# A change to a kernel

A Trainium2 kernel in raw Bass. Each change is traced through the code before it is run; then its result is given, and at the end why.

## The inputs

From the reference program:

~~~python
D_MODEL = 1024
BATCH = 1
SEQ = 512
DEPTH = 2
CHUNK = 64
Q_BLOCK = 128
HEAD_DIM = 64
ROPE_THETA = 10000.0
EPS = 1e-6
A_HEADS = 8
A_LAT = 128
IDX_HEADS = 4
IDX_DIM = 64
TOPK_MAX = 256
B_HEADS = 4
B_VDIM = 2 * HEAD_DIM
C_GROUPS = 8
C_WIDTH = C_GROUPS * HEAD_DIM
SGU_BLOCK = 128
D_WIDTH = 512
CONV_W = 31
D_FF = 2816
PLE_DIM = 256
EVEN_SIZES = (A_HEADS * HEAD_DIM, HEAD_DIM, A_LAT, IDX_HEADS * IDX_DIM, IDX_DIM, IDX_HEADS,
              B_HEADS * 2 * HEAD_DIM, B_HEADS * 2 * HEAD_DIM, B_HEADS * B_VDIM)
EVEN_IN = sum(EVEN_SIZES)
EVEN_OUT = A_HEADS * HEAD_DIM + B_HEADS * B_VDIM
ODD_IN = 2 * C_WIDTH + 2 * D_WIDTH
ODD_OUT = C_WIDTH + D_WIDTH
N_EVEN = (DEPTH + 1) // 2
N_ODD = DEPTH // 2
_first_inputs = first_inputs
_narrow_inputs = first_inputs
EXPAND = 2
D_INNER = EXPAND * D_MODEL
N_MEM = 256
NEG = -1e30
BIG = 1e30
POOL_WINDOWS = (2, 4, 8, 16)
POOL_WIDTH = 3 * D_INNER // 8
POOL_GROUP = POOL_WIDTH // len(POOL_WINDOWS)
RET_HEADS = 4
def setup_inputs(seed=0):
    out = dict(first_inputs(seed))
    for name, value in second_inputs(seed + 1).items():
        if name != "x":
            out[name + "_2"] = value
    return out
def setup_inputs(seed=0):
    import zlib
    import numpy as np
    out = dict(_drawn_inputs(seed))
    spreads = {}
    factors = {'ple_g': 3.066,
     'mem_2': 8.0,
     'norm_g_2': 8.0,
     'mem_norm_g_2': 8.0,
     'rel_bias_2': 200.0,
     'ev_w_in_2': 8.0,
     'ev_pool_w_2': 8.0,
     'ev_pool_scale_2': 8.0,
     'ev_w_mem_kv_2': 8.0,
     'ev_w_out_2': 8.0,
     'od_w_in_2': 8.0,
     'od_cmp_pe_2': 8.0,
     'od_cmp_w1_2': 8.0,
     'od_cmp_b1_2': 168.401,
     'od_cmp_w2_2': 8.0,
     'od_w_mem_kv_2': 8.0,
     'od_w_out_2': 8.0}
    for name, (base, spread) in spreads.items():
        noise = np.random.default_rng([zlib.crc32(name.encode()), seed]).standard_normal(out[name].shape)
        drawn = base * np.exp(spread * noise) if base else spread * noise
        out[name] = __import__('jax').numpy.asarray(drawn.astype(out[name].dtype))
    for name, factor in factors.items():
        out[name] = (out[name] * factor).astype(out[name].dtype)
    return out
~~~

## The kernel

This version passes the check below. Parts that the changes do not touch are left out, as marked.

~~~python
from contextlib import ExitStack
import numpy as np
import concourse.bass as bass
from concourse import mybir
from concourse.alu_op_type import AluOpType as ALU
F32 = mybir.dt.float32
F32R = mybir.dt.float32r
I32 = mybir.dt.int32
ACT = mybir.ActivationFunctionType
P = 128
SEQ = 512
TT = SEQ // P
# ... lines 13 to 15 left out
FT = DFF // P
EPS = 1e-6
BIG = 1e30
# ... lines 19 to 23 left out
RET_H, RET_DV = 4, 192
# ... lines 25 to 39 left out
def constant_pack():
# ... lines 41 to 49 left out
    out["chunkmask"] = np.where((y[None, :] >= 448) & (p[:, None] < 64), f(BIG), f(0)).astype(f)
# ... lines 51 to 68 left out
    return np.concatenate(out, axis=1).astype(np.float32)
# ... lines 70 to 103 left out
KEYS_BEGUN = 2
# ... lines 105 to 164 left out
        at, _ = STREAM_AT[stage]
# ... lines 166 to 202 left out
def lay_vectors(inputs):
    out = np.zeros((P, VEC_TOTAL), np.float32)
    for name, arr, idx, w in VEC:
        at, n = VEC_AT[name]
        a = inputs[arr] if idx is None else inputs[arr][idx]
# ... lines 208 to 213 left out
    at = VEC_AT["conv_w"][0]
    out[:, at:at + 124] = inputs["d_conv_w"][0].reshape(31, 4, P).transpose(2, 1, 0).reshape(P, 124)
    at = VEC_AT["lams"][0]
    for j, arr in enumerate(("b_lam_q1", "b_lam_k1", "b_lam_q2", "b_lam_k2")):
        out[0:64, at + j] = inputs[arr][0]
    at = VEC_AT["cmp_b1"][0]
    out[:, at:at + 4] = inputs["od_cmp_b1_2"][0].reshape(4, P).T
    at = VEC_AT["cmp_pe"][0]
# ... lines 222 to 225 left out
        self.handle, self.base = handle, 0
    def at(self, n):
        return self.base + n
    def token(self, n=0):
        return self.handle, self.base + n
    def advance(self, n):
        self.base += n
# ... lines 233 to 240 left out
class Core:
    def __init__(self, nc, ctx, dram):
# ... lines 243 to 257 left out
        self.vec = sb("vec", [P, VEC_TOTAL])
        self.arena_n = (nc.sbuf_top - nc.sbuf_base) // 4 - 8
        self.arena = sb("arena", [P, self.arena_n])
        self.ps = ctx.enter_context(nc.psum_tensor("ps", [P, 8, SEQ], F32))
        names = ("product_done", "evacuated", "squares_done", "pairs_done", "sum_done", "root_done", "vec_chain",
# ... lines 263 to 269 stand in the diff
                 "proj_part", "proj_read", "rope_swapped", "rope_added", "roped", "factor_ready", "lifted", "lift_copied", "sub_squared", "sub_summed",
                 "sub_rooted", "sub_inverted", "sub_spread", "sub_made", "sub_applied")
        self.s = {n: Signal(ctx.enter_context(nc.semaphore(n))) for n in names}
        self.slab_loaded = [ctx.enter_context(nc.semaphore(f"slab_loaded{i}")) for i in range(RING)]
        self.x_loaded = [ctx.enter_context(nc.semaphore(f"x_loaded{i}")) for i in range(4)]
        self.aux = Signal(ctx.enter_context(nc.semaphore("aux_loaded")))
        self.stored = Signal(ctx.enter_context(nc.semaphore("stored")))
# ... lines 277 to 281 left out
        self.bank_read = [None] * 8
# ... lines 283 to 288 left out
    def at(self, off, *shape):
        n = int(np.prod(shape))
        assert off + n <= self.arena_n, (off, shape, self.arena_n)
        a = self.arena[:, off:off + n]
        if len(shape) == 2:
            a = a.rearrange("p (a b) -> p a b", b=shape[1])
        elif len(shape) == 3:
            a = a.rearrange("p (a b c) -> p a b c", b=shape[1], c=shape[2])
        return a
    def bank(self, pe, b):
        if self.bank_read[b]:
            pe.wait_ge(*self.bank_read[b])
# ... lines 301 to 310 left out
    def slabs_end(self, signal, values):
        self.slab_end += [(signal.handle, v) for v in values]
    def slabs_upto(self, sp, upto):
        while self.loaded < min(NSLAB, upto):
# ... lines 315 to 319 left out
    def stream(self, sp, end=None):
        for token in self.early_after:
# ... lines 322 to 326 left out
        for dst, src, signal in self.late:
            sp.wait_ge(self.stored.handle, self.stored.at(0))
            sp.dma_start(dst, src).then_inc(signal.handle, 16)
        self.early, self.early_after, self.late = [], [], []
    def high(self, act, upto):
        while self.highs < min(NSLAB, upto):
# ... lines 333 to 347 left out
    def lows_upto(self, pool, upto):
        while self.lows < min(NSLAB, upto):
# ... lines 350 to 375 left out
def start(k, cos, sin):
# ... lines 377 to 385 left out
    negated, product, copied = s["frev_negated"], s["frev_made"], s["frev_copied"]
    dots, lam_sum, lam_exp = s["lam_dots"], s["lam_sum"], s["lam_exp"]
    def tables(dve):
# ... lines 389 to 391 left out
        nc.vector.memset(tab[32:33, :], BIG).then_inc(negated.handle, 1)
# ... lines 393 to 399 left out
    def copy(act):
        for j in range(2):
            act.wait_ge(product.handle, j + 1)
            nc.scalar.copy(frev[0:NSA_H, j * SEQ:(j + 1) * SEQ], k.ps[0:NSA_H, 6 + j, :]).then_inc(copied.handle, 1)
# ... lines 404 to 407 left out
        k.bank_read[6] = lam_exp.handle, 1
# ... lines 409 to 415 left out
    def store(sp):
        sp.wait_ge(copied.handle, 2)
        sp.dma_start(k.dram["frev"], frev[0:NSA_H, :]).then_inc(k.stored.handle, 16)
        sp.wait_ge(k.stored.handle, k.stored.at(16))
        for p in range(0, P, P // COPIES):
            k.slabs_upto(sp, k.loaded + 1)
            sp.dma_start(k.dram["frev_copies"][p:p + P // COPIES],
                         bass.AP(k.dram["frev"].tensor, 0, [[0, P // COPIES], [FREV, NSA_H],
                                                            [1, TURN]])).then_inc(k.stored.handle, 16)
    with Stage(nc) as block:
        @block.sync
        def _(sp):
            sp.dma_start(k.vec[:, :], k.dram["vec"]).then_inc(s["vec_loaded"].handle, 16)
# ... lines 429 to 432 left out
            sp.dma_start(k.cst[:, :], k.dram["cst"]).then_inc(s["cst_loaded"].handle, 16)
# ... lines 434 to 438 left out
        def _(act):
            act.wait_ge(s["vec_loaded"].handle, 16)
# ... lines 441 to 452 left out
    aside = Aside(pe={4: reverse, 6: lam_product}, act={5: copy, 7: lam_power}, dve={2: tables, 8: lam}, sync=store)
# ... lines 454 to 456 left out
        self.handle, self.base = signal.handle, signal.base
        signal.advance(n)
    def at(self, n):
        return self.base + n
    def token(self, n):
        return self.handle, self.base + n
class Sums:
    def __init__(self, k):
# ... lines 465 to 468 left out
        self.squared, self.added, self.summed, self.rooted, self.inverted = (
            Reserved(s[n], count) for n, count in (("feed_squared", KT), ("feed_added", KT - 1), ("feed_summed", 1),
# ... lines 471 to 484 left out
    def total(self, pe, bank):
        k = self.k
        pe.wait_ge(k.s["cst_loaded"].handle, 16)
# ... lines 488 to 490 left out
        k.bank_read[bank] = self.rooted.token(1)
    def sqrt(self, act, bank):
        k = self.k
        act.wait_ge(self.summed.handle, self.summed.at(1))
        if k.s["inverted"].base:
            act.wait_ge(*k.s["inverted"].token())
        k.nc.scalar.activation(self.root, k.ps[:, bank, :], ACT.Sqrt, bias=k.c("eps"),
                               scale=1.0 / D).then_inc(self.rooted.handle, 1)
    def invert(self, dve):
        k = self.k
        dve.wait_ge(self.rooted.handle, self.rooted.at(1))
        k.nc.vector.reciprocal(k.inv[:, :], self.root).then_inc(self.inverted.handle, 1)
        dve.wait_ge(self.inverted.handle, self.inverted.at(1))
class Closing(Sums):
    def __init__(self, k, off):
# ... lines 506 to 508 left out
        self.squared, self.added, self.summed, self.rooted, self.inverted = (
            Reserved(s[n], count) for n, count in (("feed_squared", KT), ("feed_added", 3), ("feed_summed", 1),
# ... lines 511 to 520 left out
    def pairs(self, pool):
# ... lines 522 to 550 left out
    def over_partitions(self, pe):
# ... lines 552 to 557 left out
        ins.then_inc(self.inverted.handle, 1)
# ... lines 559 to 581 left out
    def first_two(self, pe, slabs, done, bank=0, chunk=1):
# ... lines 583 to 602 left out
class MeanSquare:
    def __init__(self, k, src, n=SEQ, inv=None, written=False):
        self.k, self.src, self.n, self.written, self.bank = k, src, n, written, 0
# ... lines 606 to 608 left out
        self.squared, self.paired, self.summed, self.rooted = (k.s[n] for n in ("squares_done", "pairs_done", "sum_done",
                                                                               "root_done"))
        self.inverted = k.s["inverted"]
    def act(self, act):
# ... lines 613 to 621 left out
        if self.inverted.base:
            act.wait_ge(*self.inverted.token())
# ... lines 624 to 633 left out
    def pe(self, pe):
        k, n = self.k, self.n
        for j in range(KT // 2):
            pe.wait_ge(self.paired.handle, self.paired.at(j + 1))
            if j == 0:
                k.bank(pe, self.bank)
            k.nc.tensor.matmul(k.ps[:, self.bank, 0:n], k.c("ones"), self.pair[:, j % 2, 0:n], start=(j == 0),
                               stop=(j == KT // 2 - 1)).then_inc(self.summed.handle, 1)
    def dve(self, dve):
        dve.wait_ge(self.rooted.handle, self.rooted.at(1))
        self.k.nc.vector.reciprocal(self.inv, self.root[:, 0:self.n]).then_inc(self.inverted.handle, 1)
        dve.wait_ge(*self.inverted.token(1))
# ... lines 646 to 652 left out
        self.k.bank_read[self.bank] = self.rooted.token()
# ... lines 654 to 824 left out
    for u, token in enumerate(tokens):
# ... lines 826 to 896 left out
        self.n, self.bank = len(heights), bank
# ... lines 898 to 933 left out
    def pe(self, pe, bank_free=None):
        k = self.k
        for i, w in enumerate(self.heights):
            hi, lo = k.slab(pe, self.first + i, P)
            pe.wait_ge(self.los.handle, self.los.at(i + 1))
            for m in range(KT):
                b = (self.bank + m) % 8
                if i == 0:
                    (bank_free or k.bank)(pe, b)
                ins = k.product(k.ps[:, b, :], (hi[0:w, m, :], lo[0:w, m, :]),
                                (k.r_hi[0:w, i % 2, :], k.r_lo[0:w, i % 2, :]), i == 0, i == self.n - 1)
                if i == self.n - 1:
                    ins.then_inc(self.done.handle, 1)
            if i < self.n - 1:
                ins.then_inc(self.part.handle, 1)
        if self.square:
            self.square.pe(pe)
    def dve(self, dve, begun=0):
# ... lines 952 to 986 left out
def rows_add(k, stage, x, heights, scale, bank=0, feed=None, sums=None):
# ... lines 988 to 1016 left out
    def pe(self, pe):
        k = self.k
        w = [k.slab(pe, self.first + i, P) for i in range(2)]
        pe.wait_ge(self.low.handle, self.low.at(2))
        for m in range(KT):
            b = 6 + m % 2
            if m < 2:
                k.bank(pe, b)
            else:
                pe.wait_ge(self.read.handle, self.read.at(m - 1))
            for i, (hi, lo) in enumerate(w):
                ins = k.product(k.ps[:, b, :], (hi[:, m, :], lo[:, m, :]), (k.r_hi[:, i, :], k.r_lo[:, i, :]), i == 0, i == 1)
            ins.then_inc(self.done.handle, 1)
# ... lines 1030 to 1039 left out
def ffn(k, name, layer, feed, rotary=None, projection=None, aside=None, following=None, chunk=1, base=0):
# ... lines 1041 to 1046 left out
    def at(f):
        return first + 2 * f + (2 if projection and f > PROJECT_AFTER else 0)
# ... lines 1049 to 1054 left out
    with Stage(nc) as block:
# ... lines 1056 to 1064 left out
        def _(pe):
# ... lines 1066 to 1082 left out
            def bank_free(pe, b):
# ... lines 1084 to 1088 left out
                else:
                    last = max(f for f in range(FT) if f % 3 == (b - base) // 2)
                    pe.wait_ge(up_scaled.handle, up_scaled.at(last + 1))
# ... lines 1092 to 1227 left out
        self.first, self.last, self.dst, self.clamp, self.steps = first, last, dst, clamp, steps
        self.w = key.shape[-1]
def attention(k, units, scratch, background=(), after=(), in_place=True):
# ... lines 1231 to 1233 left out
    pt = k.at(scratch + 2560, 2, SEQ)
# ... lines 1235 to 1238 left out
    scored, biased, expd = s["scores_done"], s["biased"], s["exp_done"]
    diag, turned, copied = s["diag_done"], s["turned"], s["turned_copied"]
    summed, stored = s["out_done"], s["out_copied"]
    group = np.cumsum([u.first for u in units]) - 1
    last_of = {int(group[i]): i for i in range(n)}
    with Stage(nc) as block:
        @block.tensor
        def _(pe):
            def scores(i):
# ... lines 1248 to 1254 left out
                nc.tensor.matmul(k.ps[:, i % 4, 0:u.w], u.q, u.key, start=True, stop=True).then_inc(scored.handle, 1)
            def turn(i):
                u = units[i]
                pe.wait_ge(diag.handle, diag.at(i + 1))
                if i >= 2:
                    pe.wait_ge(copied.handle, copied.at(i - 1))
                else:
                    k.bank(pe, 4 + i)
                for j, (rows, _) in enumerate(u.v):
                    dst, p = k.ps[0:rows, 4 + i % 2, j * P:(j + 1) * P], ex[:, i % 5, j * P:j * P + rows]
                    if in_place:
                        ins = nc.tensor.transpose(dst, p, k.c("ident"))
                    else:
                        ins = nc.tensor.matmul(dst, p, dg[:, i % 3, :], start=True, stop=True)
                ins.then_inc(turned.handle, 1)
            def values(i):
                u = units[i]
                g = int(group[i])
                pe.wait_ge(copied.handle, copied.at(i + 1))
                if u.first and g >= 2:
                    pe.wait_ge(stored.handle, stored.at(g - 1))
                elif u.first:
                    k.bank(pe, 6 + g)
                for j, (rows, v) in enumerate(u.v):
                    ins = nc.tensor.matmul(k.ps[0:v.shape[-1], 6 + g % 2, 0:P], v, pt[0:rows, i % 2, j * P:(j + 1) * P],
                                           start=(u.first and j == 0), stop=(u.last and j == len(u.v) - 1))
                ins.then_inc(summed.handle, 1)
# ... lines 1282 to 1289 left out
        def _(dve):
            def bias(i):
                u = units[i]
                dve.wait_ge(scored.handle, scored.at(i + 1))
                if i >= 5:
                    dve.wait_ge(turned.handle, turned.at(i - 4))
                nc.vector.tensor_tensor_reduce(ex[:, i % 5, 0:u.w], k.ps[:, i % 4, 0:u.w], u.bias, 1.0, 3e38,
                                               ALU.add, ALU.min, low[:, i % 5:i % 5 + 1]).then_inc(biased.handle, 1)
            def diagonal(i):
                u = units[i]
                dve.wait_ge(expd.handle, expd.at(i + 1))
# ... lines 1301 to 1303 left out
                else:
                    src, dst = k.c("ident"), dg[:, i % 3, :]
                    if i >= 3:
                        dve.wait_ge(turned.handle, turned.at(i - 2))
# ... lines 1308 to 1311 left out
                ins.then_inc(diag.handle, 1)
            def store(g):
                u = units[last_of[g]]
                dve.wait_ge(summed.handle, summed.at(last_of[g] + 1))
                e = u.v[0][1].shape[-1]
                if u.clamp:
                    ins = nc.vector.tensor_scalar(u.dst, k.ps[0:e, 6 + g % 2, 0:P], -BIG, BIG, ALU.max, ALU.min)
                else:
                    ins = nc.vector.tensor_copy(u.dst, k.ps[0:e, 6 + g % 2, 0:P])
                ins.then_inc(stored.handle, 1)
            steps = iter(background)
            needed = max(u.steps for u in units)
# ... lines 1324 to 1342 left out
        def _(act):
            def exponentials(i):
                u = units[i]
                act.wait_ge(biased.handle, biased.at(i + 1))
                nc.scalar.activation(ex[:, i % 5, 0:u.w], ex[:, i % 5, 0:u.w], ACT.Exp, bias=low[:, i % 5:i % 5 + 1],
                                     scale=-1.0, accum_out=tot[:, i % 5:i % 5 + 1]).then_inc(expd.handle, 1)
            def copy(i):
                u = units[i]
                rows, m = u.v[0][0], len(u.v)
                act.wait_ge(turned.handle, turned.at(i + 1))
                if i >= 2:
                    act.wait_ge(summed.handle, summed.at(i - 1))
                nc.scalar.copy(pt[0:rows, i % 2, 0:m * P], k.ps[0:rows, 4 + i % 2, 0:m * P]).then_inc(copied.handle, 1)
# ... lines 1356 to 1378 left out
class SplitScores:
# ... lines 1380 to 1383 left out
        self.q_high, self.q_low, self.keys_high, self.keys_low = (k.s[n] for n in ("q_high", "q_low", "keys_high", "keys_low"))
# ... lines 1385 to 1387 left out
        k, at = self.k, slice(slot * P, (slot + 1) * P)
        return (k.r_hi[:, b % 2, at], k.r_lo[:, b % 2, at]), (self.k_hi[:, chunk, 0:w], self.k_lo[:, chunk, 0:w])
    def high(self, b):
        k = self.k
        k.nc.scalar.copy(self.buffer(k.r_hi, b), self.queries[b]).then_inc(self.q_high.handle, 1)
    def low(self, dve, b):
        k = self.k
        dve.wait_ge(self.q_high.handle, self.q_high.at(b + 1))
        k.nc.vector.tensor_tensor(self.buffer(k.r_lo, b), self.queries[b], self.buffer(k.r_hi, b).bitcast(F32),
                                  ALU.subtract).then_inc(self.q_low.handle, 1)
    def ahead(self, dve, evacuated):
        nc = self.k.nc
        dve.wait_ge(*evacuated)
        for b in range(2):
            nc.vector.tensor_copy(self.buffer(self.k.r_hi, b), self.queries[b]).then_inc(self.q_high.handle, 1)
            self.low(dve, b)
            for c in range(2 * b, 2 * b + 2):
                nc.vector.tensor_copy(self.k_hi[:, c, :], self.keys[:, c, :]).then_inc(self.keys_high.handle, 1)
                dve.wait_ge(self.keys_high.handle, self.keys_high.at(c + 1))
                nc.vector.tensor_tensor(self.k_lo[:, c, :], self.keys[:, c, :], self.k_hi[:, c, :].bitcast(F32),
                                        ALU.subtract).then_inc(self.keys_low.handle, 1)
    def advance(self):
        for g, n in ((self.q_high, len(self.queries)), (self.q_low, len(self.queries)), (self.keys_high, 4), (self.keys_low, 4)):
            g.advance(n)
def group_attention(k, groups, scratch, vcmp, spread, projected, values_ready, mask_gates, split):
# ... lines 1413 to 1416 left out
    pt = k.at(scratch + 2560, 2, SEQ)
    exc = k.at(scratch + 3584, 2, P)
    low, tot, inv = (k.at(scratch + 3840 + 13 * j, 13) for j in range(3))
    scored, biased, expd = s["scores_done"], s["biased"], s["exp_done"]
    diag, turned, copied = s["diag_done"], s["turned"], s["turned_copied"]
    summed, stored = s["out_done"], s["out_copied"]
# ... lines 1423 to 1426 left out
    with Stage(nc) as block:
        @block.tensor
        def _(pe):
            def scores(i):
# ... lines 1431 to 1438 left out
                elif u.split:
                    pe.wait_ge(split.keys_low.handle, split.keys_low.at(4))
                    pe.wait_ge(split.q_low.handle, split.q_low.at(b + 1))
# ... lines 1442 to 1444 left out
                ins.then_inc(scored.handle, 1)
            def turn(i):
                b, u = units[i]
                pe.wait_ge(diag.handle, diag.at(i + 1))
                if i >= 2:
                    pe.wait_ge(copied.handle, copied.at(i - 1))
                else:
                    k.bank(pe, 4 + i)
                if isinstance(u, Four):
                    ins = nc.tensor.transpose(k.ps[:, 4 + i % 2, 0:P], exc[:, b % 2, :], k.c("ident"))
                else:
                    for j in range(len(u.v)):
                        ins = nc.tensor.transpose(k.ps[:, 4 + i % 2, j * P:(j + 1) * P], ex[:, i % 5, j * P:(j + 1) * P],
                                                  k.c("ident"))
                ins.then_inc(turned.handle, 1)
            def values(i):
                b, u = units[i]
                if i == 0:
                    pe.wait_ge(*values_ready)
                pe.wait_ge(copied.handle, copied.at(i + 1))
                if isinstance(u, Four):
                    if b >= 2:
                        pe.wait_ge(stored.handle, stored.at(b - 1))
                    else:
                        k.bank(pe, 6 + b)
                    ins = nc.tensor.matmul(k.ps[:, 6 + b % 2, :], vcmp, spread[b % 2], start=True, stop=False)
                else:
                    for j, v in enumerate(u.v):
                        ins = nc.tensor.matmul(k.ps[:, 6 + b % 2, u.slot * P:(u.slot + 1) * P], v,
                                               pt[:, i % 2, j * P:(j + 1) * P], start=False,
                                               stop=(i % per == per - 1 and j == len(u.v) - 1))
                ins.then_inc(summed.handle, 1)
# ... lines 1477 to 1485 left out
        def _(dve):
            def bias(i):
                b, u = units[i]
                dve.wait_ge(scored.handle, scored.at(i + 1))
                if i >= 5:
                    dve.wait_ge(turned.handle, turned.at(i - 4))
# ... lines 1492 to 1501 left out
            def diagonal(i):
# ... lines 1503 to 1505 left out
                dve.wait_ge(expd.handle, expd.at(i + 1))
# ... lines 1507 to 1516 left out
                ins.then_inc(diag.handle, 1)
            def store(b):
                dve.wait_ge(summed.handle, summed.at((b + 1) * per))
                src = k.ps[:, 6 + b % 2, :].rearrange("p (a b c) -> p a b c", a=2, b=2)
                nc.vector.tensor_copy(groups[b][2], src).then_inc(stored.handle, 1)
# ... lines 1522 to 1533 left out
        def _(act):
            def exponentials(i):
# ... lines 1536 to 1544 left out
                ins.then_inc(expd.handle, 1)
            def copy(i):
                b, u = units[i]
                act.wait_ge(turned.handle, turned.at(i + 1))
                if i >= 2:
                    act.wait_ge(summed.handle, summed.at(i - 1))
                if isinstance(u, Four):
                    for h in range(4):
                        rows = slice(32 * h, 32 * h + 32)
                        ins = nc.scalar.copy(spread[b % 2][rows, h * P:(h + 1) * P], k.ps[rows, 4 + i % 2, 0:P])
                else:
                    m = len(u.v) * P
                    ins = nc.scalar.copy(pt[:, i % 2, 0:m], k.ps[:, 4 + i % 2, 0:m])
                ins.then_inc(copied.handle, 1)
            for i in range(n + 3):
# ... lines 1560 to 1563 left out
                if i % per == 2 and 2 <= i // per + 1 < len(split.queries):
                    act.wait_ge(scored.handle, scored.at(i // per * per))
# ... lines 1566 to 1568 left out
    for i in range(2):
        k.bank_read[4 + (n - 1 - i) % 2] = copied.token(n - i)
        k.bank_read[6 + (len(groups) - 1 - i) % 2] = stored.token(len(groups) - i)
    for g in (scored, biased, expd, diag, turned, copied, summed):
        g.advance(n)
    stored.advance(len(groups))
# ... lines 1575 to 1608 left out
def dense_rope(k, stage, jobs, half, cos, sin, scratch, norm=None):
# ... lines 1610 to 1612 left out
    rank = {m: a for a, m in enumerate(m for m in range(n) if jobs[m][1] is not None)}
    other, turn = k.at(scratch, 2, SEQ), k.at(scratch + 1024, SEQ)
# ... lines 1615 to 1622 left out
    with Stage(nc) as block:
# ... lines 1624 to 1685 left out
        def _(dve):
            if norm:
                norm.dve(dve)
            def rope(m):
# ... lines 1690 to 1693 left out
                nc.vector.scalar_tensor_tensor(turn, other[:, m % 2, :], of, sin, ALU.mult, ALU.mult).then_inc(added.handle, 1)
                dve.wait_ge(added.handle, added.at(m + 1))
                ins = nc.vector.tensor_tensor(x, x, turn, ALU.add)
# ... lines 1697 to 1758 left out
def select_keys(k, dve, dots, cut, iw, scores, top):
# ... lines 1760 to 1774 left out
    for i in range(1, TT):
# ... lines 1776 to 1781 left out
        k.vlink(nc.vector.tensor_scalar(work, work, gone, BIG, ALU.not_equal, ALU.mult))
        yield i, w
class Pair:
    def __init__(self, i, q, key, bias, v, out, joined):
        self.i, self.q, self.key, self.bias, self.v, self.out, self.joined = i, q, key, bias, v, out, joined
        self.w = P * (i + 1)
def paired_attention(k, pairs, scratch, turned_at, gate, work, begun, lift, subln, rows):
    nc, s = k.nc, k.s
    n = len(pairs)
    ex = [k.at(scratch + 1024 * j, 2, SEQ) for j in range(3)]
    dg = [k.at(scratch + 3072 + 2 * P * j, 2, P) for j in range(2)]
    low, tot, inv = (k.at(scratch + 3584 + 6 * j, 3, 2) for j in range(3))
    pt = [k.at(at, 2, SEQ) for at in turned_at]
    scored, biased, expd, factor = s["scores_done"], s["biased"], s["exp_done"], s["factor_ready"]
    diag, turned, copied, summed, stored = (s[x] for x in ("diag_done", "turned", "turned_copied", "out_done", "out_copied"))
    weight = np.cumsum([p.i + 1 for p in pairs])
# ... lines 1798 to 1808 stand in the diff
    turns = max(max(lift_at), norm_at + 7, n + 3) + 1
    with Stage(nc) as block:
        @block.tensor
        def _(pe):
            def scores(p):
                u = pairs[p]
# ... lines 1815 to 1821 left out
                ins.then_inc(scored.handle, 1)
            def turn(p):
                u = pairs[p]
                pe.wait_ge(diag.handle, diag.at(p + 1))
                if p >= 1:
                    pe.wait_ge(copied.handle, copied.at(p))
                for j in range(2):
                    if p == 0:
                        k.bank(pe, 4 + j)
                    for t in range(u.i + 1):
                        ins = nc.tensor.matmul(k.ps[:, 4 + j, t * P:(t + 1) * P], ex[p % 3][:, j, t * P:(t + 1) * P],
                                               dg[p % 2][:, j, :], start=True, stop=True)
                ins.then_inc(turned.handle, 1)
# ... lines 1835 to 1861 stand in the diff
                u = pairs[p]
                dve.wait_ge(scored.handle, scored.at(p + 1))
                if p >= 3:
                    dve.wait_ge(turned.handle, turned.at(p - 2))
                for j in range(2):
                    nc.vector.tensor_tensor_reduce(ex[p % 3][:, j, 0:u.w], k.ps[:, 2 * (p % 2) + j, 0:u.w], u.bias, 1.0, 3e38,
                                                   ALU.add, ALU.min, low[:, p % 3, j:j + 1]).then_inc(biased.handle, 1)
            def invert(p):
                dve.wait_ge(expd.handle, expd.at(p + 1))
                ins = nc.vector.reciprocal(inv[:, p % 3, :], tot[:, p % 3, :])
# ... lines 1872 to 1893 stand in the diff
        @block.scalar
        def _(act):
            def scale(p):
                act.wait_ge(factor.handle, factor.at(p + 1))
                if p >= 2:
                    act.wait_ge(turned.handle, turned.at(p - 1))
                for j in range(2):
                    ins = nc.scalar.activation(dg[p % 2][:, j, :], gate if pairs[p].joined and j else k.c("ident"), ACT.Copy, scale=inv[:, p % 3, j:j + 1])
                ins.then_inc(diag.handle, 1)
            def exponentials(p):
                u = pairs[p]
# ... lines 1905 to 1909 left out
                ins.then_inc(expd.handle, 1)
            def copy(p):
                u = pairs[p]
                act.wait_ge(turned.handle, turned.at(p + 1))
                if p >= 2:
                    act.wait_ge(summed.handle, summed.at(p - 1))
                nc.scalar.copy(pt[p % 2][:, :, 0:u.w], k.ps[:, 4:6, 0:u.w]).then_inc(copied.handle, 1)
# ... lines 1917 to 1930 stand in the diff
                if it == n:
                    for i in range(2):
                        subln.applied_to(act, i)
                        rows.round(act, i)
                if it in lift_at:
                    lift.act(act, lift_at[it])
        @block.vector
        def _(dve):
            for i in range(2):
                rows.rest(dve, i)
    for b in range(4):
# ... lines 1942 to 1950 stand in the diff
    def __init__(self, k, uv, latent, out, loaded):
        s = k.s
        self.k, self.uv, self.latent, self.out, self.loaded = k, uv, latent, out, loaded
        self.lifted, self.copied = Reserved(s["lifted"], TT), Reserved(s["lift_copied"], TT)
    def pe(self, pe, i, ready):
        k = self.k
        pe.wait_ge(*ready)
        pe.wait_ge(*self.loaded)
        k.bank(pe, self.BANK)
        for h in range(8):
            lo = 64 * (h % 2)
            ins = k.nc.tensor.matmul(k.ps[lo:lo + 64, self.BANK, h // 2 * P:(h // 2 + 1) * P],
                                     self.uv[:, h * 64:(h + 1) * 64], self.latent(i)[:, h // 2, h % 2, :], start=True, stop=True)
        ins.then_inc(self.lifted.handle, 1)
        k.bank_read[self.BANK] = self.copied.token(i + 1)
# ... lines 1966 to 1970 left out
class SubNorm:
    BANK = 7
    def __init__(self, k, o, small, gain, work):
# ... lines 1974 to 1976 left out
        self.squared, self.summed, self.rooted, self.inverted = (
            Reserved(s[x], m) for x, m in (("sub_squared", 4), ("sub_summed", 1), ("sub_rooted", 1), ("sub_inverted", 1)))
        self.spread, self.made, self.applied = (Reserved(s[x], 4) for x in ("sub_spread", "sub_made", "sub_applied"))
        self.stored = None
    def act(self, act, it):
        k, nc = self.k, self.k.nc
        if it == 0:
            act.wait_ge(*self.stored)
# ... lines 1985 to 1991 left out
        if 2 <= it < 6:
            h = it - 2
            if h == 0:
                act.wait_ge(self.inverted.handle, self.inverted.at(1))
# ... lines 1996 to 1999 left out
    def pe(self, pe, it):
        k, nc = self.k, self.k.nc
        if it == 0:
            k.bank(pe, self.BANK)
            for h in range(4):
                pe.wait_ge(self.squared.handle, self.squared.at(h + 1))
                for t in range(TT):
                    ins = nc.tensor.matmul(k.ps[:, self.BANK, h * TT + t:h * TT + t + 1],
                                           self.work(h)[:, t // 2, t % 2, :], k.c("ones")[:, 0:1], start=True, stop=True)
            ins.then_inc(self.summed.handle, 1)
            k.bank_read[self.BANK] = self.rooted.token(1)
        if 3 <= it < 7:
            h = it - 3
            pe.wait_ge(self.spread.handle, self.spread.at(h + 1))
            k.bank(pe, self.BANK)
            nc.tensor.matmul(k.ps[:, self.BANK, :], k.c("ones"), self.work(h), start=True,
                             stop=True).then_inc(self.made.handle, 1)
            k.bank_read[self.BANK] = self.applied.token(h + 1)
    def dve(self, dve, it):
# ... lines 2019 to 2021 left out
        if it == 2:
            dve.wait_ge(self.rooted.handle, self.rooted.at(1))
            k.vlink(nc.vector.reciprocal(self.inv, self.root))
            nc.vector.scalar_tensor_tensor(self.inv, self.root, OVERFLOW, self.inv, ALU.is_lt,
                                           ALU.mult).then_inc(self.inverted.handle, 1)
# ... lines 2027 to 2033 left out
def even_mixer(k, cos, sin):
# ... lines 2035 to 2046 left out
    k.early, k.early_after = [(uv, k.dram["w_uv"])], [k.stored.token()]
# ... lines 2048 to 2057 left out
    begun = dense_t(k, "ev_t0", [322], lambda j, t, ps: nc.scalar.copy(tv[:, t, 0:322], ps), before=other_halves)
# ... lines 2059 to 2063 left out
    cut = index_dots(k, iq, ik, dots, begun[0], (roped[-1], k.stored.token()), 4)
    work = select_keys(k, nc.vector, dots, cut, iw, negmask, small[:, 8:16])
    spent = []
    def select_first(dve):
        k.vlink(nc.vector.tensor_copy(negmask[:, 0, 0:P], k.c("chunkmask")[:, SEQ - P:SEQ]))
        k.vlink(nc.vector.tensor_scalar(weighted, k.c("ident"), small[:, 5:6], None, ALU.mult))
        spent.append(sum(next(work)[1] for _ in range(5 * (TT - 1) + SELECT_FIRST)))
# ... lines 2071 to 2082 left out
    pairs = [f(i, j) for j in range(4) for f, i in ((differential, 3), (sparse, 0), (differential, 2))]
    pairs += [f(i, j) for j in range(4) for f, i in ((differential, 1), (differential, 0))]
    pairs += [sparse(i, j) for i in (1, 2, 3) for j in range(4)]
    feed = Feed(k, "ffn2_g0")
    dense = qk[:, 8:16, :].rearrange("p a (b c) -> p a b c", c=P)
    subln = SubNorm(k, o, small, k.at(ex_at + 3616, 32), lambda h: dense[:, 2 * h:2 * h + 2, 0:4:3, :])
    lift = Lift(k, uv, latents, o, uv_loaded)
    rows = Rows(k, "ev_out", o, [P] * KT,
                lambda m, ps: nc.vector.tensor_tensor(k.h[:, m, :], ps, k.h[:, m, :], ALU.add), order=EV_ROWS, feed=feed)
    paired_attention(k, pairs, ex_at, turned_at, weighted,
                     work, spent[0], lift, subln, rows)
    def tile_ready(act, i):
        if EV_ROWS[i] >= 4:
            subln.applied_to(act, EV_ROWS[i] - 4)
    rows.alone(tile_ready, begun=2)
# ... lines 2098 to 2103 left out
    summed, centred, squared, sums, rooted, used = (s["product_done"], s["dve_step"], s["squares_done"], s["sum_done"],
                                                    s["root_done"], s["dve_read"])
# ... lines 2106 to 2175 left out
def odd_mixer(k):
# ... lines 2177 to 2187 left out
    diag = k.at(18088, 31, P)
# ... lines 2189 to 2191 left out
    at = VEC_AT["conv_w"][0]
    last = 3
# ... lines 2194 to 2204 left out
    gated, convolved, copied = s["conv_gated"], s["conv_done"], s["conv_copied"]
# ... lines 2206 to 2208 left out
        ins = nc.vector.tensor_tensor(g[:, c, 30:], g[:, c, 30:], a[:, c, :], ALU.mult)
# ... lines 2210 to 2213 left out
    def convolve(dve, read):
        assert k.lows == first_slab + SPLIT
        k.low_by_vector(dve)
        for c in range(3):
# ... lines 2218 to 2230 left out
            if c == 1:
                dve.wait_ge(read.handle, read.at(2 * last + 2))
# ... lines 2233 to 2236 left out
    values = dense_t(k, "od_t", [512], lambda j, t, ps: nc.scalar.activation(vt[:, t, :], ps, ACT.Gelu_apprx_tanh))
    rooted, normed, mixed, read = s["root_done"], s["dve_step"], s["product_done"], s["dve_read"]
    summed, centred, squared, sums, lrooted, used = (s["sum_done"], s["tmp_ready"], s["conv_squared"], s["pe_step2"],
                                                     s["act_step"], s["conv_done"])
    mix_done = s["mix_done"]
# ... lines 2242 to 2248 left out
    with Stage(nc) as block:
# ... lines 2250 to 2292 left out
        def _(act):
# ... lines 2294 to 2296 left out
            nc.scalar.activation(o[:, 4 + last, :], k.ps[:, conv_bank, :], ACT.Identity,
                                 bias=k.v("conv_b", last)).then_inc(copied.handle, 1)
# ... lines 2299 to 2304 left out
            for gp in range(2):
                act.wait_ge(mix_done.handle, mix_done.at(gp + 1))
                rows.round(act, gp)
            act.wait_ge(rows.part.handle, rows.part.at(1))
            act.wait_ge(mix_done.handle, mix_done.at(3))
            rows.round(act, 2)
            k.high(act, rows.first + SPLIT)
            for c in range(4):
                act.wait_ge(used.handle, used.at(c + 1))
                nc.scalar.activation(o[:, 4 + c, :], o[:, 4 + c, :], ACT.Silu, bias=k.v("dln_b", c),
                                     scale=k.v("dln_g", c)).then_inc(s["conv_silu"].handle, 1)
        @block.vector
        def _(dve):
            def apply(gp):
# ... lines 2319 to 2328 left out
                nc.vector.tensor_tensor(o[:, gp, :], o[:, gp, :], acc[:, gp, :], ALU.mult).then_inc(mix_done.handle, 1)
            dve.wait_ge(*mixing_loaded)
            for t in range(TT):
                dve.wait_ge(*values[t])
# ... lines 2333 to 2358 left out
    k.bank_read[conv_bank] = copied.token(1)
    k.bank_read[total_bank] = centred.token(4)
    k.bank_read[square_bank] = lrooted.token(1)
# ... lines 2362 to 2368 left out
    def tile_ready(act, i):
        if OD_ROWS[i] < 4:
            act.wait_ge(mix_done.handle, mix_done.at(OD_ROWS[i] + 1))
        else:
            act.wait_ge(s["conv_silu"].handle, OD_ROWS[i] - 3)
    rows.alone(tile_ready, begun=3)
# ... lines 2375 to 2377 left out
class MemoryNorm:
    def __init__(self, k, loaded):
# ... lines 2380 to 2384 left out
        bank = 6
        squared, summed, rooted, inverted = s["mem_squared"], s["mem_summed"], s["mem_rooted"], s["mem_inverted"]
# ... lines 2387 to 2425 left out
def mem_keys_values(k, layer, ready, norm, sums):
# ... lines 2427 to 2435 left out
    begun = KEYS_BEGUN if layer == 0 else 0
# ... lines 2437 to 2541 left out
        at = 0
# ... lines 2543 to 2567 left out
    nc, done, copied = k.nc, k.s["product_done"], k.s["pool_copied"]
# ... lines 2569 to 2588 left out
        k.bank_read[m] = copied.token(m + 1)
# ... lines 2590 to 2596 left out
        self.k, self.copied = k, copied
        self.sq, self.root, self.inv = k.at(19456, 2, SEQ), k.at(22664, SEQ), k.at(23176, SEQ)
        self.x = [[(out[lo:hi, c, :], lo, hi) for c, lo, hi, _ in RET_PARTS[h]] for h in range(RET_H)]
        self.squared, self.summed, self.rooted, self.normed = (
            Reserved(s[n], m * RET_H) for n, m in (("ret_squared", 2), ("ret_summed", 1), ("ret_rooted", 1),
                                                   ("ret_normed", 1)))
# ... lines 2603 to 2616 left out
        k.bank_read[7] = self.rooted.token(h + 1)
# ... lines 2618 to 2635 left out
def retention(k, q, key, v, out, decay, scr, centred, centre_last):
    nc, s = k.nc, k.s
    att = k.at(scr, 2, SEQ)
    scored, decayed, summed, copied = s["scores_done"], s["biased"], s["out_done"], s["out_copied"]
# ... lines 2640 to 2642 left out
    with Stage(nc) as block:
        @block.tensor
        def _(pe):
            def scores(u):
# ... lines 2647 to 2651 left out
                nc.tensor.matmul(k.ps[:, u % 2, 0:SEQ - j * P], key[:, h, j * P:(j + 1) * P], q[:, h, j * P:],
                                 start=True, stop=True).then_inc(scored.handle, 1)
            def values(u):
                h, j = u // TT, u % TT
                pe.wait_ge(decayed.handle, decayed.at(u + 1))
                pe.wait_ge(*centred[h // 2 * TT + j])
                if j == 0 and h >= 2:
                    pe.wait_ge(copies.handle, copies.at(2 * (h - 1)))
                for m, (_, lo, hi, c) in enumerate(RET_PARTS[h]):
                    if j == 0 and h < 2:
                        k.bank(pe, 2 + 2 * h + m)
                    ins = nc.tensor.matmul(k.ps[lo:hi, 2 + 2 * (h % 2) + m, j * P:SEQ], v[:, j, c:c + hi - lo],
                                           att[:, u % 2, 0:SEQ - j * P], start=(j == 0), stop=(j == TT - 1))
                ins.then_inc(summed.handle, 1)
# ... lines 2666 to 2674 left out
        def _(dve):
            for u in range(n):
                h, j = u // TT, u % TT
                dve.wait_ge(scored.handle, scored.at(u + 1))
# ... lines 2679 to 2690 left out
            def copy(h):
                act.wait_ge(summed.handle, summed.at((h + 1) * TT))
                for m, (c, lo, hi, _) in enumerate(RET_PARTS[h]):
                    nc.scalar.copy(out[lo:hi, c, :], k.ps[lo:hi, 2 + 2 * (h % 2) + m, :]).then_inc(copies.handle, 1)
# ... lines 2695 to 2700 left out
        k.bank_read[b] = decayed.token(n - 1 + b)
# ... lines 2702 to 2705 left out
    last = RET_H - 1
# ... lines 2707 to 2720 left out
    rows.alone(begun=2)
# ... lines 2722 to 2784 left out
    done, read, copied = s["product_done"], s["evacuated"], s["cmp_copied"]
# ... lines 2786 to 2882 left out
        k.bank_read[b] = copied.token(b + 1)
    cleared.advance(3)
    evacuated = read.token(n)
    k.bank_read[3] = hidden.token(4)
# ... lines 2887 to 2892 left out
def second_odd(k, mem_ready, sums):
# ... lines 2894 to 2927 left out
    values = dense_t(k, "nsav", [274, 274], evac, meanwhile=lambda dve: split.ahead(dve, projected))
    with Stage(nc) as block:
        @block.vector
        def _(dve):
            dve.wait_ge(s["bias_loaded"].handle, 16)
# ... lines 2933 to 2935 left out
    for at, (i, lo) in enumerate(tiles):
# ... lines 2937 to 2951 left out
def finish(k, closing):
# ... lines 2953 to 2955 left out
    with Stage(nc) as block:
        @block.vector
        def _(dve):
            closing.invert(dve)
            dve.wait_ge(closing.inverted.handle, closing.inverted.at(1))
# ... lines 2961 to 2970 left out
        def _(sp):
            for c in range(0, KT, 2):
                sp.wait_ge(ready.handle, ready.at(c + 2))
                sp.dma_start(k.dram["out"][:, c:c + 2, :], out[:, c:c + 2, :]).then_inc(k.stored.handle, 16)
            sp.wait_ge(k.stored.handle, k.stored.at(16 * KT // 2))
# ... lines 2976 to 3040 left out
~~~

## The check

Each version is built for the chip and then run in the instruction-level simulator with its race detector on. The run must end, and the outputs must be finite and agree with the reference within bounds. A version can fail by a data race, a semaphore race, a deadlock, NaN or inf, wrong values, a read of memory that it has not written, or a refusal by the build. The simulator fills memory that was never written with NaN and refuses most reads of bytes that still belong to an earlier tile. The race detector takes semaphore waits and drains, with what follows from them, as order. Queue order serves between TensorE's matmuls and transposes, except in the row-tile case below; on another engine it does not order a compute instruction's write after an earlier compute instruction's read, whatever the distance. It also counts as data races, when nothing orders them, two engines on one PSUM bank and 32-partition quadrant, reads included; two matmuls from different row tiles of one tiling mode into one bank and quadrant; and two Pool instructions in which different Q7 cores both read or both write the same 16 partitions, the cores being counted from each operand's start partition. A wait on an engine's compute instruction covers its earlier compute instructions. Most reads of SBUF or PSUM bytes last written under another tensor's name are refused, padding included.

## Change 1, to the kernel above

~~~diff
--- before.py
+++ after.py
@@ -263,7 +263,7 @@
                  "pool_chain", "act_step", "dve_step", "pe_step", "pe_step2", "pool_step", "dve_read", "scores_done",
                  "biased", "exp_done", "diag_done", "turned", "turned_copied", "out_done", "out_copied", "tmp_ready",
                  "high_done", "split_done", "raw_done", "hi_done", "lo_done", "x_ready", "h_written", "row_part",
-                 "row_done", "row_read", "conv_gated", "conv_done", "conv_copied", "conv_squared", "conv_silu", "mix_done", "inverted", "cmp_copied", "cmp_cleared", "q_high", "q_low", "keys_high", "keys_low", "pool_copied", "row_high", "row_low", "cst_loaded", "vec_loaded", "bias_loaded", "feed_high", "feed_ready", "feed_squared", "feed_added",
+                 "row_done", "row_read", "conv_gated", "conv_done", "conv_copied", "conv_squared", "conv_silu", "mix_done", "inverted", "cmp_copied", "cmp_cleared", "joined_stored", "q_high", "q_low", "keys_high", "keys_low", "pool_copied", "row_high", "row_low", "cst_loaded", "vec_loaded", "bias_loaded", "feed_high", "feed_ready", "feed_squared", "feed_added",
                  "feed_summed", "feed_rooted", "feed_inverted", "gate_scaled", "up_scaled", "frev_negated", "frev_made", "frev_copied",
                  "lam_dots", "values_centred", "ret_squared", "ret_summed", "ret_rooted", "ret_normed", "closing_spread", "lam_sum", "lam_exp", "mem_squared", "mem_summed",
                  "mem_rooted", "mem_inverted", "mem_scaled", "mem_rounded", "mem_ready", "p_high", "p_low", "proj_done",
@@ -1798,11 +1798,19 @@
     last = {p.i: j for j, p in enumerate(pairs) if not p.joined}
     needed = {p.i: j for j, p in reversed(list(enumerate(pairs))) if not p.joined}
     joined = 1 + max(j for j, p in enumerate(pairs) if p.joined)
-    norm_at = joined + 3
-    subln.stored = stored.token(joined)
+    norm_at = joined + 4
+    of_joined = s["joined_stored"]
+    together = np.cumsum([1 if p.joined else 0 for p in pairs])
+    subln.stored = of_joined.token(int(together[-1]))
+    def stored_token(p):
+        return of_joined.token(int(together[p])) if pairs[p].joined else stored.token(p + 1 - int(together[p]))
+    def due(it, behind):
+        return [p for p in range(n) if p + behind + (1 if p < joined else 0) == it]
+    def out_bank(p):
+        return 6 + (p % 2 if p < joined else 0)
     lift_at, free = {}, 0
     for i in range(TT):
-        free = max(free + 1, last[i] + 4)
+        free = max(free + 1, last[i] + (5 if last[i] < joined else 4))
         if norm_at <= free < norm_at + 8:
             free = norm_at + 8
         lift_at[free] = i
@@ -1835,27 +1843,25 @@
             def values(p):
                 u = pairs[p]
                 pe.wait_ge(copied.handle, copied.at(p + 1))
-                if p >= 1:
-                    pe.wait_ge(stored.handle, stored.at(p))
-                else:
-                    k.bank(pe, 6)
+                k.bank(pe, out_bank(p))
+                k.bank_read[out_bank(p)] = stored_token(p)
                 for j in range(2):
                     to = 0 if u.joined else j * P
                     for t in range(u.i + 1):
-                        ins = nc.tensor.matmul(k.ps[:, 6, to:to + P], u.v[t], pt[p % 2][:, j, t * P:(t + 1) * P],
+                        ins = nc.tensor.matmul(k.ps[:, out_bank(p), to:to + P], u.v[t], pt[p % 2][:, j, t * P:(t + 1) * P],
                                                start=(t == 0 and not (u.joined and j)),
                                                stop=(t == u.i and not (u.joined and j == 0)))
                 ins.then_inc(summed.handle, 1)
             for it in range(turns):
                 if it < n:
                     scores(it)
-                if 1 <= it < n + 1:
-                    turn(it - 1)
-                if 2 <= it < n + 2:
-                    values(it - 2)
+                for p in due(it, 1):
+                    turn(p)
+                for p in due(it, 2):
+                    values(p)
                 subln.pe(pe, it - norm_at)
                 if it in lift_at:
-                    lift.pe(pe, lift_at[it], stored.token(last[lift_at[it]] + 1))
+                    lift.pe(pe, lift_at[it], stored_token(last[lift_at[it]]))
         @block.vector
         def _(dve):
             def bias(p):
@@ -1872,22 +1878,23 @@
                 ins.then_inc(factor.handle, 1)
             def store(p):
                 dve.wait_ge(summed.handle, summed.at(p + 1))
-                nc.vector.tensor_scalar(pairs[p].out, k.ps[:, 6, 0:P], -BIG, BIG, ALU.max,
-                                        ALU.min).then_inc(stored.handle, 1)
+                nc.vector.tensor_scalar(pairs[p].out, k.ps[:, out_bank(p), 0:P], -BIG, BIG, ALU.max,
+                                        ALU.min).then_inc(of_joined.handle, 1)
             spent = begun
-            due = [weight[p] / weight[needed[TT - 1] - 1] for p in range(n)]
+            share = [weight[p] / weight[needed[TT - 1] - 1] for p in range(n)]
             upto = np.cumsum([5 * P * (2 + 3 + 4)] + [(2 * (TOPK // 8) + 1) * P * (i + 1) for i in range(1, TT)])
             for it in range(turns):
-                if 3 <= it < n + 3 and pairs[it - 3].joined:
-                    store(it - 3)
+                for p in due(it, 3):
+                    if pairs[p].joined:
+                        store(p)
                 if it < n:
                     if not pairs[it].joined and pairs[it].i > 0:
                         assert spent >= upto[pairs[it].i]
                     bias(it)
-                    if spent < begun + min(1.0, due[it]) * (upto[-1] - begun):
+                    if spent < begun + min(1.0, share[it]) * (upto[-1] - begun):
                         spent += next(work)[1]
                     invert(it)
-                    while spent < begun + min(1.0, due[it]) * (upto[-1] - begun):
+                    while spent < begun + min(1.0, share[it]) * (upto[-1] - begun):
                         spent += next(work)[1]
                 subln.dve(dve, it - norm_at)
             assert next(work, None) is None
@@ -1917,14 +1924,15 @@
             def store(p):
                 act.wait_ge(summed.handle, summed.at(p + 1))
                 nc.scalar.copy(pairs[p].out,
-                               k.ps[:, 6, 0:2 * P].rearrange("p (a b) -> p a b", b=P)).then_inc(stored.handle, 1)
+                               k.ps[:, out_bank(p), 0:2 * P].rearrange("p (a b) -> p a b", b=P)).then_inc(stored.handle, 1)
             for it in range(turns):
-                if 3 <= it < n + 3 and not pairs[it - 3].joined:
-                    store(it - 3)
+                for p in due(it, 3):
+                    if not pairs[p].joined:
+                        store(p)
                 if it < n:
                     exponentials(it)
-                if 1 <= it < n + 1:
-                    copy(it - 1)
+                for p in due(it, 1):
+                    copy(p)
                 if it < n:
                     scale(it)
                 subln.act(act, it - norm_at)
@@ -1942,9 +1950,11 @@
         k.bank_read[b] = biased.token(2 * n - 4 + (b if n % 2 == 0 else (b + 2) % 4) + 1)
     for b in range(2):
         k.bank_read[4 + b] = copied.token(n)
-    k.bank_read[6] = stored.token(n)
-    for g in (scored, expd, factor, diag, turned, copied, summed, stored):
+    k.bank_read[6] = stored_token(n - 1)
+    for g in (scored, expd, factor, diag, turned, copied, summed):
         g.advance(n)
+    stored.advance(n - int(together[-1]))
+    of_joined.advance(int(together[-1]))
     biased.advance(2 * n)
 class Lift:
     BANK = 7
~~~

### Trace

1. The diff, hunk by hunk.
   - Names list: one new semaphore, `joined_stored`.
   - Setup: `norm_at` goes from `joined + 3` to `joined + 4`. New are `of_joined`, `together`, `stored_token`, `due` and `out_bank`. `subln.stored` moves to `of_joined`. `lift_at` uses +5 for early pairs.
   - PE: `values` writes PSUM bank 6 or 7 through `k.bank`/`k.bank_read`. Turn and values iterations come from `due`. The lift token changes.
   - DVE: joined stores read `out_bank(p)` and increment `of_joined`. The local `due` is renamed `share`.
   - ACT: stores read `out_bank(p)`. Copies and stores follow `due`.
   - End: `bank_read[6]`, and separate advances for `stored` and `of_joined`.

2. Numbers. `pairs` has 12 entries (differential 3, sparse 0, differential 2, four times), then 8 differential, then 12 sparse, so n = 32. The constructors are left out. The DVE/ACT split of outputs and the gate fit differential = joined. Then sparse 0 sits at p = 1, 4, 7, 10 and `joined` = 20. `together` ends at 16, with together[10] = 7 and together[18] = 15. `last` = {0:10, 1:23, 2:27, 3:31} and `norm_at` = 24.
   `lift_at`: i=0 gives max(1, 15) = 15. i=1 gives 27, pushed to 32. i=2 gives 33 and i=3 gives 35. `turns` = 36.

3. Does `due` cover every pair once? For p < 20, turn/copy falls at p+2, values at p+3, store at p+4. For p >= 20 these are p+1, p+2, p+3. At the seam, it=21 gives [19, 20] for behind 1, it=22 gives [19, 20] for values, and it=23 gives [19, 20] for stores. The last store, p=31, is at it 34 < 36. Every pair appears once and in ascending order, so cumulative counts such as `summed.at(p + 1)` still name the right pair.

4. Store tokens. Could a wait be met by the wrong increment? DVE increments only `of_joined`, on joined pairs in order; ACT increments only `stored`, on the others in order. Pair 10 is `stored.token(11 - 7)` = 4, the fourth sparse store. Pair 20 is 21-16 = 5. Pair 18 is joined token 15. The last is 32-16 = 16, and the advances are 16 and 16. `subln.stored` is joined token 16, pair 19. Each semaphore has one incrementing engine, and the counts agree.

5. Bank 6. values(0) uses the inherited `bank_read[6]`. values(2) waits on pair 0's store, and so on. values(18) waits on pair 16. values(20), also bank 6, finds pair 18's token: joined 15. From p=21 each waits on its predecessor's store, as `stored.token(5)` for p=21. Each token is issued by the engine that reads the bank, so no two engines share it unordered.

6. Bank 7 also belongs to `Lift` and `SubNorm`, so could an odd early pair collide with them? At PE it 14, values(11) sets bank 7 to pair 11's token. At it 15, values(12) uses bank 6, then `lift.pe` calls `k.bank(pe, 7)`, waiting on DVE store(11), and sets `self.copied.token(i + 1)`. At it 16, values(13) calls `k.bank(pe, 7)` and waits for that lift copy. The tokens are exchanged in PE emission order. values(19) at it 22 is the last attention use. `SubNorm.pe` at it 24 calls `k.bank` and gets joined token 16. Later lifts at 32, 33 and 35 wait on the norm's applied tokens or the preceding lift. The alternation is guarded.

7. Double buffers with the longer delay. `ex[p % 3]`: bias(p) waits `turned.at(p - 2)`, i.e. turn(p-3), emitted at PE it p-1 for early p. `dg[p % 2]`: scale(p) waits `turned.at(p - 1)`, turn(p-2), which is at PE it p for p-2 < 20. ACT's copy(p-2) in that same trip already needs it, before scale. `pt[p % 2]`: copy(p) waits `summed.at(p - 1)`, values(p-2). Banks 4 and 5: turn(p) waits `copied.at(p)`. `inv[p % 3]` is protected through bias(p), turn(p-3), then diag of scale(p-3). Two live slots are enough for `dg` and `pt`, and three for `ex`.

8. Does the seam deadlock? Trip 21 on PE: scores(21), turn(19), turn(20), values(18). turn(19) needs scale(19) from ACT trip 19 and copy(18) from ACT trip 20. turn(20) needs scale(20) from ACT trip 20 and copy(19). copy(19) needs turn(19) and values(17), the latter in PE trip 20. ACT then runs copy(20), needing turn(20) and values(18). values(18) needs copy(18) and DVE store(16) in trip 20, neither of which needs copy(20). scale(21) follows. DVE trip 21 needs values(17), then scores(21) and turn(18). No cycle.
   Trip 22: turn(21) needs scale(21) and copy(20). values(19) needs copy(19) and store(17) in DVE trip 21. values(20) needs copy(20) and store(18) at the start of DVE trip 22, which needs only values(18). Trip 23: values(21) waits on ACT store(20), which needs values(20) from trip 22. It drains.

9. First and mid trips. Trip 2: PE turn(0) needs scale(0). ACT copy(0) then precedes scale(2), which needs `turned.at(1)`. That is turn(0). Trip 15: the lift waits `stored.token(4)`, ACT store(10) in trip 14, itself waiting values(10) in PE trip 13. Both hold.

10. The norm is one trip later; does its workspace meet the late sparse outputs? `work(h)` is `dense[:, 2h:2h+2, 0:4:3, :]`; its last PE read for head h is at it 27+h, h=3 at it 30. values(28) is emitted in trip 30 before that read, so store(28) does not cover work(3). The address of `latents(3)` is left out. If it reuses tile 3 of `dense` by head, store(28+j) writes head j after values(28+j) at PE trip 30+j, later than the read at 27+j, which would be safe. Nothing printed shows a mismatched sharing, so this stays a residual uncertainty.
    The squares begin after all 16 joined stores, and these imply that every differential score read is finished.

11. Norm progress. PE trips 24 to 30 follow ACT's squares and spreads in the same relative trips as before. ACT's `if it == n` at 32 waits on applied heads produced from PE trips 27 and 28. The printed chain has them before ACT trip 32, and DVE does not need ACT trip 32 first. Some `SubNorm.dve` lines are left out.

12. Matmul flags and operands. A sparse pair writes two column ranges, the first group complete before the second `start`; a joined pair accumulates in one range. Both stay in one bank and 256 fp32 columns at most. The Trainium skill's PSUM page says `first_mm` clears bits only in its own bank, so alternating 6 and 7 disturbs nothing. DVE and ACT may both read PSUM.

13. Build matters. The rename to `share` keeps `due` a closure name in the DVE function. The skill gives 256 semaphores per core; one more is asked for. The total cannot be formed from the printed lines. No SBUF grows.

14. Exit. `bank_read[6]` is the token of pair 31 and bank 7 keeps the last lift copy; both are computed before the advances.

15. Forecast: the riskiest access is the odd early pairs' use of bank 7 between lift and norm. It is closed by `k.bank(pe, out_bank(p))` with `k.bank_read[out_bank(p)] = stored_token(p)`. No certain fault was found; the left-out latent layout and norm lines hold the remaining risk. A pass is expected.

Verdict before the run: it passes the check (chance of passing: 85 in 100).

### Result

The version passed the check.

## Why change 1 passed

A near version failed with a data race:

~~~text
PsumBankConflict: PSUM bank conflict (core 0): Activation READ(ps) and the earlier PE WRITE(ps) both use PSUM bank 7, partitions 0-31, and nothing orders them: the earlier instruction is PE instruction #2355 and engine Activation is only synchronized with PE instructions through #2347.
Prior Instruction I-4331 :  PE Matmult out=[dt.float32@ps_set+3584:[[4096, 128], [1, 128]]] in=[dt.float32@arena_set+3072:[[23689, 128], [1, 128]], dt.float32@arena_set+8324:[[23689, 128], [1, 128]]] start_tensor_calc=False stop_tensor_calc=True tile_size=(128, 128) tile_position=(0, 0)  update:S[out_done]++1
[cut]
~~~

From that version to this one:

~~~diff
--- before.py
+++ after.py
@@ -1809,6 +1809,4 @@
     def out_bank(p):
         return 6 + (p % 2 if p < joined else 0)
-    def user_before(p):
-        return max((q for q in range(p) if out_bank(q) == out_bank(p)), default=None)
     lift_at, free = {}, 0
     for i in range(TT):
@@ -1846,8 +1844,5 @@
                 u = pairs[p]
                 pe.wait_ge(copied.handle, copied.at(p + 1))
-                if user_before(p) is None:
-                    k.bank(pe, out_bank(p))
-                else:
-                    pe.wait_ge(*stored_token(user_before(p)))
+                k.bank(pe, out_bank(p))
                 k.bank_read[out_bank(p)] = stored_token(p)
                 for j in range(2):
~~~

The weak place is PSUM bank 7, shared by odd early pairs and `Lift`. By the printed schedule, PE trip 14 runs values(11), trip 15 runs `lift.pe`, and trip 16 runs values(13). Two lines keep this right: `k.bank(pe, out_bank(p))` waits on whoever last registered the bank, and `k.bank_read[out_bank(p)] = stored_token(p)` registers the pair. So values(13) waits on the lift's `self.copied.token(i + 1)`.

The near version called `k.bank` only when `user_before(p) is None`. Otherwise it waited on the previous attention user's store and so overlooked the lift. Its message shows a PE matmul that updates `out_done`, writing bank 7 at 3584 = 7 × 512, against an Activation read synchronized only through #2347.

The pair is not named; likely it is values(13) against the lift's copy. If #2347 is the lift's last matmul, 8 more reach #2355: scores(16) 2 (body left out), turn(14) 4, values(13) 2. The last of these has start False and stop True, as printed.

The deciding rule is the checker's, as in the message: two engines on one bank and 32-partition quadrant need an order. The Trainium skill's PSUM page calls the same overlap a collision.

The trace in hindsight. The forecast was right. Step 6 decided it: values(11), the lift and values(13) take bank 7 in turn, and `k.bank(pe, 7)` makes values(13) wait for the lift's copy, which is exactly what the near version lacked. The recounted numbers hold: `norm_at` 24, lifts at 15, 32, 33 and 35, `turns` 36, and 16 joined stores.

Steps 2, 10 and 11 rested on left-out constructors, the `latents` layout and `SubNorm` lines, and step 6 on the left-out `Lift` copy. Step 13 could not total the semaphores. The pass settles these doubts for the build and the simulator. On the chip, this was not run.

To carry over. When a change moves a stage's output into a PSUM bank that a helper also uses, check that each write waits on the bank's latest user of any kind, not just the same stage's previous user, and that it registers its own reader.
